# A change to a kernel

A Trainium2 kernel in Tile for eight cores. Each change is traced through the code before it is run; then its result is given, and at the end why.

## The inputs

From the reference program:

~~~python
D_MODEL = 1024
BATCH = 1
SEQ = 1024
DEPTH = 1
N_MIXERS = 2
N_LAYERS_A = (DEPTH + N_MIXERS - 1) // N_MIXERS
N_LAYERS_B = DEPTH // N_MIXERS
N_META = 16
D_RNN = D_MODEL
N_LRU_BLOCKS = 4
LRU_BLOCK = D_RNN // N_LRU_BLOCKS
CONV_WIDTH = 4
LRU_C = 8.0
HEAD_DIM = 64
N_Q_HEADS = D_MODEL // HEAD_DIM
N_KV_HEADS = 4
Q_PER_KV = N_Q_HEADS // N_KV_HEADS
WINDOW = 128
QKV_WIDTH = (N_Q_HEADS + 2 * N_KV_HEADS) * HEAD_DIM
N_BUCKETS = 32
MAX_EXACT = N_BUCKETS // 2
MAX_DISTANCE = WINDOW
N_EXPERTS = 64
TOP_K = 8
N_GROUPS = 8
TOPK_GROUPS = 4
D_EXPERT = 256
D_SHARED = 256
ROUTED_SCALE = 2.5
EXPERT_BLOCK = 256
ALPHA = (2 * DEPTH) ** 0.25
BETA = (8 * DEPTH) ** -0.25
LN_EPS = 1e-5
kernel_name = "hybrid_rglru_swa_sink_moe_deepnorm"
_drawn_inputs = setup_float32
def setup_float32(seed: int = 0) -> dict:
    key = jax.random.key(0)
    ks = jax.random.split(key, 24)
    f32 = jnp.float32
    nrm = lambda k, s, sc: jax.random.normal(k, s, f32) * sc
    u = jax.random.uniform(ks[8], (N_LAYERS_A, D_RNN), f32, minval=0.9, maxval=0.999)
    s8 = u ** (1.0 / LRU_C)
    a_param = jnp.log(s8) - jnp.log1p(-s8)
    return {
        "x": nrm(ks[0], (BATCH, SEQ, D_MODEL), 1.0),
        "meta_tokens": nrm(ks[1], (N_META, D_MODEL), 1.0),
        "rg_w_in": nrm(ks[2], (N_LAYERS_A, D_MODEL, 2 * D_RNN), D_MODEL ** -0.5),
        "rg_b_in": nrm(ks[3], (N_LAYERS_A, 2 * D_RNN), 0.01),
        "rg_conv_w": nrm(ks[4], (N_LAYERS_A, CONV_WIDTH, D_RNN), CONV_WIDTH ** -0.5),
        "rg_conv_b": nrm(ks[5], (N_LAYERS_A, D_RNN), 0.01),
        "rg_w_gates": nrm(ks[6], (N_LAYERS_A, N_LRU_BLOCKS, LRU_BLOCK, 2 * LRU_BLOCK), LRU_BLOCK ** -0.5),
        "rg_b_gates": nrm(ks[7], (N_LAYERS_A, N_LRU_BLOCKS, 2 * LRU_BLOCK), 0.01),
        "rg_a_param": a_param,
        "rg_w_out": nrm(ks[9], (N_LAYERS_A, D_RNN, D_MODEL), D_RNN ** -0.5 * BETA),
        "attn_w_qkv": nrm(ks[10], (N_LAYERS_B, D_MODEL, QKV_WIDTH), D_MODEL ** -0.5),
        "attn_sinks": nrm(ks[11], (N_LAYERS_B, N_Q_HEADS), 1.0),
        "attn_w_o": nrm(ks[12], (N_LAYERS_B, N_Q_HEADS * HEAD_DIM, D_MODEL), (N_Q_HEADS * HEAD_DIM) ** -0.5 * BETA),
        "rel_bias_table": nrm(ks[13], (N_BUCKETS, N_Q_HEADS), 0.5),
        "ln_gain": 1.0 + nrm(ks[14], (DEPTH, 2, D_MODEL), 0.02),
        "ln_bias": nrm(ks[15], (DEPTH, 2, D_MODEL), 0.02),
        "router_w": nrm(ks[16], (DEPTH, D_MODEL, N_EXPERTS), D_MODEL ** -0.5),
        "router_bias": nrm(ks[17], (DEPTH, N_EXPERTS), 0.01),
        "expert_w_gu": nrm(ks[18], (DEPTH, N_EXPERTS, D_MODEL, 2 * D_EXPERT), D_MODEL ** -0.5),
        "expert_w_down": nrm(ks[19], (DEPTH, N_EXPERTS, D_EXPERT, D_MODEL), D_EXPERT ** -0.5 * BETA),
        "shared_w_gu": nrm(ks[20], (DEPTH, D_MODEL, 2 * D_SHARED), D_MODEL ** -0.5),
        "shared_w_down": nrm(ks[21], (DEPTH, D_SHARED, D_MODEL), D_SHARED ** -0.5 * BETA),
    }
def setup_float32(seed=0):
    import zlib
    import numpy as np
    out = dict(_drawn_inputs(seed))
    spreads = {}
    factors = {'rg_b_gates': 16.76}
    for name, (base, spread) in spreads.items():
        noise = np.random.default_rng([zlib.crc32(name.encode()), seed]).standard_normal(out[name].shape)
        drawn = base * np.exp(spread * noise) if base else spread * noise
        out[name] = __import__('jax').numpy.asarray(drawn.astype(out[name].dtype))
    for name, factor in factors.items():
        out[name] = (out[name] * factor).astype(out[name].dtype)
    return out
def setup_inputs():
    return {k: jnp.asarray(v).astype(jnp.bfloat16) for k, v in setup_float32(0).items()}
~~~

## The kernel

This version passes the check below. Parts that the changes do not touch are left out, as marked.

~~~python
import concourse.bass as bass
from concourse.ap import dram_disjoint_views
from concourse import mybir
from concourse.libnrt import PhysicalAddress, get_dma_mask_from_physical, logical_to_physical_core_id
F16 = mybir.dt.float16
F32 = mybir.dt.float32
BF = mybir.dt.bfloat16
I32 = mybir.dt.int32
AF = mybir.ActivationFunctionType
OP = mybir.AluOpType
AX = mybir.AxisListType
P = 128
D = 1024
KD = 8
NC = 8
# ... lines 16 to 20 left out
EL = 8
# ... lines 22 to 33 left out
GROUPS = [list(range(8))]
# ... lines 35 to 44 left out
def kernel(tc, ins, outs):
# ... lines 46 to 52 left out
    class Ordered:
# ... lines 54 to 57 left out
        def __getattr__(self, op):
            f = getattr(self.eng, op)
            def call(*a_, **k_):
                i_ = f(*a_, **k_)
# ... lines 62 to 68 left out
    PE, DV, AC, GP = Ordered(nc.tensor), Ordered(nc.vector), Ordered(nc.scalar), Ordered(nc.gpsimd)
    def bulk_dma(o, i, window=4, gate=None):
        ins_ = nc.sync.dma_start(out=o, in_=i)
        if gate is not None:
            tc.add_manual_dep(ins_.ins, gate.ins.name, SYNC, reason="bulk gate")
        bulk.append(ins_)
        if len(bulk) > window:
            tc.add_manual_dep(ins_.ins, bulk[-1 - window].ins.name, SYNC, reason="bulk window")
        return ins_
    with (
        tc.tile_pool(name="const", bufs=1) as cp,
        tc.tile_pool(name="wts", bufs=1) as wp,
        tc.tile_pool(name="dram", bufs=1, space=bass.MemoryType.DRAM) as dr,
        tc.tile_pool(name="ps", bufs=1, space=bass.MemoryType.PSUM) as pp,
    ):
        def bank(shape, tag, dt=F32):
            return pp.tile(shape, dt, name="bank_" + tag, tag=tag, bufs=BANKS[tag])
        zero = cp.tile([P, D], BF, name="zero")
# ... lines 87 to 93 left out
        nc.vector.tensor_scalar(out=iota1[:], in0=iota_i[:], scalar1=1.0, scalar2=None, op0=OP.add)
# ... lines 95 to 98 left out
        ident = cp.tile([P, P], BF, name="ident")
        nc.vector.tensor_scalar(out=ident[:], in0=iota[:, 0:P], scalar1=pidx[:, 0:1], scalar2=None, op0=OP.is_equal)
# ... lines 101 to 103 left out
        h1all = dr.tile([1024, D], BF, name="h1all")
        acc = dr.tile([1024, D], BF, name="acc")
        hown = cp.tile([P, D], BF, name="hown")
        h1b = cp.tile([P, D], BF, name="h1b")
        lnp1 = cp.tile([P, 2, D], BF, name="lnp1")
        rb = cp.tile([P, 64], BF, name="rb")
        rw = cp.tile([P, KD, 64], BF, name="rw")
        wout = wp.tile([P, KD, D], BF, name="wout", tag="wo")
        gu_all = wp.tile([P, EL, KD, 512], BF, name="gu_all")
        dn_all = wp.tile([P, EL, 2, D], BF, name="dn_all")
        PAY = 2 * P + 4
        zsa = wp.tile([P, NC, 2 * P], BF, name="zsa", tag="sdn")
        zra = wp.tile([P, NC, 2 * P], BF, name="zra", tag="ln2")
        zrb = wp.tile([P, NC, PAY], BF, name="zrb", tag="sgu")
        lb = cp.tile([33, D], BF, name="lb")
        lq = cp.tile([4, 2, 256], BF, name="lq")
        sel4 = cp.tile([4, P], BF, name="sel4")
        perm = cp.tile([P, P], BF, name="perm")
        pavg = cp.tile([P, P], F32, name="pavg")
        exp4 = cp.tile([32, P], BF, name="exp4")
        gq = cp.tile([P, 2, 256], F32, name="gq")
        epst = cp.tile([P, 1], F32, name="epst")
        nc.gpsimd.memset(epst[:], EPS)
# ... lines 127 to 129 left out
        nc.gpsimd.tensor_scalar(out=identA[:], in0=ident[:], scalar1=AHI, scalar2=None, op0=OP.mult)
        identB = cp.tile([P, P], BF, name="identB")
        nc.gpsimd.tensor_scalar(out=identB[:], in0=ident[:], scalar1=ALO, scalar2=None, op0=OP.mult)
        GS = cp.tile([P, 2, 64], F32, name="GS")
        rbh = cp.tile([P, 64], F32, name="rbh")
        G = cp.tile([P, KD, 64], F32, name="G")
# ... lines 136 to 143 left out
        with pa_pool as pa:
            x = ins["x"][0]
            xs = gu_all[:, 6].rearrange("p k f -> p (k f)").rearrange("p (t d) -> p t d", d=D)
            zsb = pa.tile([P, NC, PAY], BF, name="zsb")
            xm = pa.tile([2 * PRE, D], BF, name="xm")
            win = gu_all[:, 7]
# ... lines 150 to 152 left out
            pid = nc.sync.partition_id()
# ... lines 154 to 162 left out
            for t in range(2):
                nc.scalar.dma_start(out=prowb[2 * t:2 * t + 2, :], in_=rows2(bin2[1 - t, bass.ds(pida // 2 * 256, 256)]))
            pidv = nc.vector.partition_id()
            pidp = nc.gpsimd.partition_id()
            blk = pid // 2
            half = pid % 2
            wv = ins["rg_w_in"][0].rearrange("(k p) f -> p k f", p=P)
            for i in range(3):
                bulk_dma(xs[:, i, :], x[bass.ds(half * HALF + i * P, P), :], **big)
            for q in range(2):
                bulk_dma(win[:, 4 * q:4 * q + 4, 0:2 * P], wv[:, 4 * q:4 * q + 4, bass.ds(blk * 256 + 1024, 256)], **big)
            bulk_dma(rw[:], ins["router_w"][0].rearrange("(k p) e -> p k e", p=P), **big)
            bulk_dma(xs[:, 3, :], x[bass.ds(half * HALF + 3 * P, P), :], **big)
            bulk_dma(wg[:], ins["rg_w_gates"][0, 0].rearrange("(k p) f -> p k f", p=P), **big)
            bulk_dma(win[:, :, 2 * P:], wv[:, :, bass.ds(blk * 256, 256)], **big)
            nc.scalar.dma_start(out=prow2[0:8, :], in_=rows2(ins["ln_gain"][0, 0]))
            nc.scalar.dma_start(out=prow2[8:16, :], in_=rows2(ins["ln_bias"][0, 0]))
            pre = [AC.preload_act_table_set("natural_log_exp_and_others")]
            bulk_dma(hown[:], x[bass.ds(half * HALF + pid // 2 * P, P), :], **big)
            wov = ins["rg_w_out"][0].rearrange("(k p) f -> p k f", p=P)
            for q in range(8):
                bulk_dma(wout[:, q, :], wov[:, q, :])
# ... lines 185 to 190 left out
            def load_expert(e, gate=None):
                g_ = gu_all[:, e]
                gv = ins["expert_w_gu"][0, e].rearrange("(k p) f -> p k f", p=P)
                for q in range(4):
                    bulk_dma(g_[:, 2 * q:2 * q + 2], gv[:, 2 * q:2 * q + 2], gate=gate)
                dv = ins["expert_w_down"][0, e].rearrange("(k p) f -> p k f", p=P)
                for q in range(2):
                    bulk_dma(dn_all[:, e, q], dv[:, q], gate=gate)
            load_expert(0)
            load_expert(1)
            hT = pa.tile([P, KD, L], BF, name="hT")
# ... lines 202 to 212 left out
            pwm = bank([P, 512], "a")
            def warm(n):
                for _ in range(n):
                    PE.matmul(pwm[:], zero[:, 0:P], zero[:, 0:512], start=True, stop=True)
# ... lines 217 to 219 left out
            DV.tensor_copy(half1[:, 0:1], flag[:, bass.ds(pidv % 2, 1)])
            DV.tensor_scalar(out=half1[:, 1:2], in0=half1[:, 0:1], scalar1=-1.0, scalar2=1.0, op0=OP.mult, op1=OP.add)
# ... lines 222 to 224 left out
            pt = bank([P, KD, 2, PRE], "t", BF)
            for k in range(KD):
                PE.transpose(pt[:, k].rearrange("p a b -> p (a b)"), xm[:, k * P:(k + 1) * P], ident[0:2 * PRE, 0:2 * PRE])
            DV.tensor_copy(hT[:, :, 0:PRE].unsqueeze(2), pt[:, :, bass.ds(pidv % 2, 1), :])
            pst = bank([P, 36], "m", BF)
            def load_tile(i):
                pt = bank([P, KD, P], "t", BF)
                for k in range(KD):
                    PE.transpose(pt[:, k, :], xs[:, i, k * P:(k + 1) * P], ident[:])
# ... lines 234 to 241 left out
            def params_b():
                PE.transpose(pst[:, 16:20], prowb[:], ident[0:4, 0:4])
                DV.tensor_copy(prm[:, 16:20], pst[:, 16:20])
            def params_a():
                PE.transpose(pst[:, 0:16], prow[:], ident[0:16, 0:16])
                DV.tensor_copy(prm[:, 0:16], pst[:, 0:16])
                AC.activation(sp[:, 0:2], ap_, AF.Abs)
                AC.activation(sp[:, 2:4], sp[:, 0:2], AF.Exp, scale=-1.0)
                AC.activation(sp[:, 4:6], sp[:, 2:4], AF.Ln, bias=1.0)
                AC.preload_act_table_set("exp_and_others")
                for j in range(2):
                    for k in range(4):
                        DV.tensor_scalar(out=diag[:, j, k, :], in0=ident[:], scalar1=prm[:, CW + 4 * j + k:CW + 1 + 4 * j + k], scalar2=None, op0=OP.mult)
            def params_c():
                DV.tensor_scalar(out=sp[:, 6:8], in0=ap_, scalar1=-1.0, scalar2=0.0, op0=OP.mult, op1=OP.max)
                DV.tensor_tensor(out=sp[:, 8:10], in0=sp[:, 4:6], in1=sp[:, 6:8], op=OP.add)
# ... lines 258 to 261 left out
            def xr_mm(c, j, pu):
                c0, c1 = chunks[c]
                for k in range(KD):
                    PE.matmul(pu, win[:, k, j * P:(j + 1) * P], hT[:, k, c0:c1], start=k == 0, stop=k == KD - 1)
            def xr_out(c, j, pu):
                c0, c1 = chunks[c]
                DV.tensor_scalar(out=xr[:, j, 3 + c0:3 + c1], in0=pu, scalar1=prm[:, BI + j:BI + 1 + j], scalar2=None, op0=OP.add)
            def conv(c, j):
                c0, c1 = chunks[c]
                pu = bank([P, c1 - c0], "y")
                for k in range(4):
                    PE.matmul(pu[:], diag[:, j, k, :], xr[:, j, c0 + k:c1 + k], start=k == 0, stop=k == 3)
                if c == 0 and j == 0:
                    AC.activation(xc[:, j, c0:c1], pu[:], AF.Identity, bias=prm[:, CB + j:CB + 1 + j])
                else:
                    DV.tensor_scalar(out=xc[:, j, c0:c1], in0=pu[:], scalar1=prm[:, CB + j:CB + 1 + j], scalar2=None, op0=OP.add)
            def gate_mm(c, j, t):
                cs = slice(*chunks[c])
                pg = bank([P, cs.stop - cs.start], "t")
                for kk in range(2):
                    PE.matmul(pg[:], wg[:, kk, t * 256 + j * P:t * 256 + (j + 1) * P], xc[:, kk, cs], start=kk == 0, stop=kk == 1)
                dst = a if t == 1 else bx
                AC.activation(dst[:, j, cs], pg[:], AF.Tanh, scale=0.5, bias=sp[:, 12 + 2 * t + j:13 + 2 * t + j])
                if t == 1:
                    AC.activation(a[:, j, cs], a[:, j, cs], AF.Exp, scale=sp[:, 10 + j:11 + j], bias=sp[:, 10 + j:11 + j])
# ... lines 287 to 294 left out
            def root(c, js):
                cs = slice(*chunks[c])
                AC.activation(a2[:, js, cs], a2[:, js, cs], AF.Sqrt, scale=-0.25, bias=sp[:, 16:17])
            def gate_fix(c, j):
                cs = slice(*chunks[c])
                DV.scalar_tensor_tensor(out=bx[:, j, cs], in0=bx[:, j, cs], scalar=1.0, in1=xc[:, j, cs], op0=OP.add, op1=OP.mult)
                if c == 0:
                    DV.tensor_scalar(out=bx[:, j, 0:PRE], in0=bx[:, j, 0:PRE], scalar1=half1[:, 1:2], scalar2=None, op0=OP.mult)
            def cum(c, j):
                cs = slice(*chunks[c])
                if c == 0:
                    DV.tensor_tensor_scan(out=ca[:, j, cs], data0=a[:, j, cs], data1=e1[:], initial=0.0, op0=OP.mult, op1=OP.add)
# ... lines 307 to 309 left out
            def y_mm(n):
                for _ in range(n):
# ... lines 312 to 315 left out
                    if k == 0:
                        py_[j] = bank([P, HALF], "g")
                    ymm.append(PE.matmul(py_[j][:], win[:, k, (2 + j) * P:(3 + j) * P], hT[:, k, PRE:], start=k == 0, stop=k == KD - 1))
# ... lines 319 to 321 left out
            pus = [bank([P, CH], "g")[:] for _ in range(2)]
# ... lines 323 to 338 left out
            PE.transpose(pst[:, 20:36], prow2[:], ident[0:16, 0:16])
            for j in range(2):
                pu = bank([P, L - CH], "g")[:]
# ... lines 342 to 361 left out
            Wb = pa.tile([P, KD, 64], F32, name="Wb")
# ... lines 363 to 370 left out
            for j in range(2):
                AC.activation(y[:, j, :], py_[j][:], AF.Gelu_apprx_tanh, bias=prm[:, BI + 2 + j:BI + 3 + j])
            ccm = tc.collective(replica_groups=GROUPS, shared_outs=[zra[:], zrb[:]], sems=2)
            cc = ccm.__enter__()
            def payload(q0, q1, j, zt_, src, E=DV, pv=pidv):
                zq = zt_[:].rearrange("p (q h) f -> p q h f", h=2)
                return E.tensor_tensor(out=zq[:, q0:q1, bass.ds(pv % 2, 1), j * P:(j + 1) * P].rearrange("p q h t -> p q (h t)"), in0=y[:, j, q0 * P:q1 * P].rearrange("p (q t) -> p q t", t=P), in1=src[:, j, PRE + q0 * P:PRE + q1 * P].rearrange("p (q t) -> p q t", t=P), op=OP.mult)
# ... lines 378 to 380 left out
            def hscan(c, j):
                cs = slice(*chunks[c])
                DV.tensor_tensor_scan(out=hs[:, j, cs], data0=a[:, j, cs], data1=bx[:, j, cs], initial=0.0 if c == 0 else hs[:, j, CH - 1:CH], op0=OP.mult, op1=OP.add)
# ... lines 384 to 395 left out
            na = cc.remote_dma_broadcast_einops(zra[:], zsa[:], remote_sem=cc.sems[0], rearrange="R p S t -> S p R t")
            DV.tensor_copy(zsf[:, :, P:], hs[:, :, L - 1].unsqueeze(1).to_broadcast([P, NC, 2]))
            plast = payload(0, 4, 1, zsb, hs)
            nb = cc.remote_dma_broadcast_einops(zrb[:].bitcast(F32), zsf, remote_sem=cc.sems[1], rearrange="R p S t -> S p R t")
            for k in range(KD):
                DV.tensor_scalar(out=G[:, k, :], in0=rw[:, k, :], scalar1=prm[:, 20 + k:21 + k], scalar2=None, op0=OP.mult)
            GP.tensor_tensor(out=Wb[:], in0=rw[:], in1=prm[:, 28:36].unsqueeze(2).to_broadcast([P, KD, 64]), op=OP.mult)
            DV.reduce_sum(GS[:, 0, :], G[:].rearrange("p k e -> p e k"), axis=AX.X)
            DV.reduce_sum(GS[:, 1, :], Wb[:].rearrange("p k e -> p e k"), axis=AX.X)
            GP.tensor_scalar(out=rbh[:], in0=rb[:], scalar1=0.5, scalar2=None, op0=OP.add)
            po = [bank([P, 512], "g") for _ in range(2)]
            GP.tensor_copy(sel4[:].rearrange("p (t c) -> p t c", c=4), ident[0:4, 0:4].unsqueeze(1).to_broadcast([4, 32, 4]))
            GP.tensor_copy(exp4[:].rearrange("p (t c) -> p t c", c=4), ident[0:32, 0:32].unsqueeze(2).to_broadcast([32, 32, 4]))
            GP.tensor_copy(perm[:].rearrange("p (t c) -> p t c", c=4), ident[:].rearrange("p (c t) -> p t c", c=4))
            def resid(q):
                for i_, idm in enumerate((identA, identB)):
                    PE.matmul(po[q][:], idm[:], hown[:, q * 512:(q + 1) * 512], start=i_ == 0, stop=False)
            def ln_bcast():
                for i_ in range(2):
                    for q in range(2):
                        h_ = slice(32 * i_, 32 * i_ + 1)
                        pb_ = bank([P, 512], "t")
                        PE.matmul(pb_[:], onesb[h_, :], lb[h_, q * 512:(q + 1) * 512], start=True, stop=True)
                        AC.copy(lnp1[:, i_, q * 512:(q + 1) * 512], pb_[:])
            ln_bcast()
            pS = bank([P, 2, 64], "m")
# ... lines 422 to 424 left out
            PE.matmul(pS[:].rearrange("p a e -> p (a e)"), onesf[:], GS[:].rearrange("p a e -> p (a e)"), start=True, stop=True)
            cc.wait_inc(cc.sems[0], na, acquire=[zra[:]])
            cc.wait_inc(cc.sems[1], nb, acquire=[zrb[:]])
            ccm.__exit__(None, None, None)
            hin = cp.tile([P, 4, 2], F32, name="hin")
            hini = DV.tensor_scalar(out=hin[:], in0=zrb[:].bitcast(F32).rearrange("p (b h) f -> p b h f", h=2)[:, :, 0, P:], scalar1=half1[:, 0:1], scalar2=None, op0=OP.mult)
            zT = cp.tile([P, KD, P], BF, name="zT")
            za4 = zra[:].rearrange("p (b h) f -> p b h f", h=2)
            zb4 = zrb[:].rearrange("p (b h) f -> p b h f", h=2)
            for k in range(KD):
                b_, j = k // 2, k % 2
                yca = za4[:, b_, bass.ds(pidv % 2, 1), j * P:(j + 1) * P].rearrange("p h f -> p (h f)")
                yhl = zb4[:, b_, bass.ds(pidv % 2, 1), j * P:(j + 1) * P].rearrange("p h f -> p (h f)")
                DV.scalar_tensor_tensor(out=zT[:, k, :], in0=yca, scalar=hin[:, b_, j:j + 1], in1=yhl, op0=OP.mult, op1=OP.add)
            def proj(q, ks):
                for k in ks:
                    PE.matmul(po[q][:], zT[:, k, :], wout[:, k, q * 512:(q + 1) * 512], start=False, stop=k == KD - 1)
            proj(0, range(KD))
            proj(1, range(4))
            for n in range(2):
                bulk_dma(accv[:, n, :], zero[:], gate=plast)
            load_expert(2, hini)
            for n in range(2, 5):
                bulk_dma(accv[:, n, :], zero[:], gate=hini)
        with tc.tile_pool(name="pm", bufs=1) as pm, tc.tile_pool(name="pw", bufs=2) as pw:
            identf = pm.tile([P, P], F32, name="identf")
            GP.tensor_copy(identf[:], ident[:])
# ... lines 452 to 467 left out
            DV.tensor_scalar(out=tid[:], in0=iota_i[:, 0:NC], scalar1=128.0, scalar2=-NOIDX, op0=OP.mult, op1=OP.add)
            DV.tensor_scalar(out=tid[:], in0=tid[:], scalar1=pidx[:, 0:1], scalar2=None, op0=OP.add)
            DV.tensor_copy(B[:, :, :, 0], tid[:].unsqueeze(2).to_broadcast([P, NC, EL]))
            zt = pm.tile([P, D], F32, name="zt", tag="zt")
            zTf = pm.tile([P, KD, P], F32, name="zTf", tag="zTf")
            st = pm.tile([P, 2, 6], F32, name="st0")
            lnw = wp.tile([P, D], F32, name="lnw", tag="wo")
            Wr = pm.tile([P, NC, EL], F32, name="Wr")
            h1views = dram_disjoint_views(h1all[:], 2)
            h1v = [v.rearrange("(r p) d -> p r d", p=P) for v in h1views]
            ptf = [None, None]
            pl = bank([P, 64], "a")
            def z_copy(q):
                sl = slice(q * 512, (q + 1) * 512)
                AC.copy(zt[:, sl], po[q][:])
                DV.bn_stats(st[:, q, :], po[q][:])
            def z_tr(q):
                ptf[q] = bank([P, 4, P], "t")
                for k in range(4):
                    PE.transpose(ptf[q][:, k, :], zt[:, (4 * q + k) * P:(4 * q + k + 1) * P], identf[:])
                AC.copy(zTf[:, 4 * q:4 * q + 4, :], ptf[q][:])
            def logits(q):
                for k in range(4 * q, 4 * q + 4):
                    PE.matmul(pl[:], zTf[:, k, :], G[:, k, :], start=k == 0, stop=k == KD - 1)
# ... lines 492 to 494 left out
            proj(1, range(7, KD))
            z_copy(1)
            AC.copy(SC[:], pS[:])
# ... lines 498 to 501 left out
            DV.bn_aggr(mv[:, 0:2], st[:].rearrange("p a b -> p (a b)"))
            DV.tensor_scalar(out=mv[:, 3:4], in0=mv[:, 1:2], scalar1=EPS, scalar2=None, op0=OP.add)
            GP.tensor_tensor(out=mv[:, 2:3], in0=mv[:, 3:4], in1=mhalf[:], op=OP.pow)
            DV.tensor_scalar(out=mv[:, 4:5], in0=mv[:, 0:1], scalar1=-1.0, scalar2=None, op0=OP.mult)
            ccm = tc.collective(replica_groups=GROUPS, shared_outs=[*h1views, Wr[:]], sems=3)
            cc = ccm.__enter__()
            nh = []
            sl = [slice(0, 512), slice(512, D), slice(512, 768), slice(768, D)]
            def ln_a(q):
                DV.scalar_tensor_tensor(out=lnw[:, sl[q]], in0=zt[:, sl[q]], scalar=mv[:, 0:1], in1=lnp1[:, 0, sl[q]], op0=OP.subtract, op1=OP.mult)
            def ln_b(q):
                DV.scalar_tensor_tensor(out=h1b[:, sl[q]], in0=lnw[:, sl[q]], scalar=mv[:, 2:3], in1=lnp1[:, 1, sl[q]], op0=OP.mult, op1=OP.add)
            def send_h1(q):
                nh.append(cc.remote_dma_broadcast_einops(h1v[q][:, :, sl[q]], h1b[:, sl[q]], remote_sem=cc.sems[q], repeat="R p d -> S p R d"))
# ... lines 516 to 520 left out
            lgi = DV.scalar_tensor_tensor(out=lg[:, 0, :], in0=SC[:, 0, :], scalar=mv[:, 4:5], in1=pl[:], op0=OP.mult, op1=OP.add)
            DV.scalar_tensor_tensor(out=lg[:, 1, :], in0=lg[:, 0, :], scalar=mv[:, 2:3], in1=SC[:, 1, :], op0=OP.mult, op1=OP.add)
            sc = pm.tile([P, 64], F32, name="sc")
            AC.activation(sc[:], lg[:, 1, :], AF.Tanh, scale=0.5)
            ln_b(2)
            ch = pm.tile([P, 8, 8], F32, name="ch")
            chf = ch[:].rearrange("p g e -> p (g e)")
            DV.scalar_tensor_tensor(out=chf, in0=sc[:], scalar=0.5, in1=rbh[:], op0=OP.mult, op1=OP.add)
            g8 = pm.tile([P, 8, 8], F32, name="g8")
            for g in range(8):
                DV.max(g8[:, g, :], ch[:, g, :])
            DV.tensor_scalar(out=sc[:], in0=sc[:], scalar1=0.5, scalar2=0.5, op0=OP.mult, op1=OP.add)
            gs = pm.tile([P, 8], F32, name="gs")
            DV.tensor_tensor(out=gs[:], in0=g8[:, :, 0], in1=g8[:, :, 1], op=OP.add)
            t8 = pm.tile([P, 8], F32, name="t8")
            DV.max(t8[:], gs[:])
            gm = pm.tile([P, 8], F32, name="gm")
            DV.tensor_scalar(out=gm[:], in0=gs[:], scalar1=t8[:, 3:4], scalar2=-1e30, op0=OP.is_lt, op1=OP.mult)
            cm = pm.tile([P, 8, 8], F32, name="cm")
            DV.tensor_tensor(out=cm[:], in0=ch[:], in1=gm[:].unsqueeze(2).to_broadcast([P, 8, 8]), op=OP.add)
            cmf = cm[:].rearrange("p g e -> p (g e)")
            e8 = pm.tile([P, 8], F32, name="e8")
            DV.max(e8[:], cmf)
            ws = pm.tile([P, 64], F32, name="ws")
            wsum = pm.tile([P, 2], F32, name="wsum")
            DV.scalar_tensor_tensor(out=ws[:], in0=cmf, scalar=e8[:, 7:8], in1=sc[:], op0=OP.is_ge, op1=OP.mult, accum_out=wsum[:, 0:1])
            DV.tensor_scalar(out=wsum[:, 1:2], in0=wsum[:, 0:1], scalar1=1e-20, scalar2=None, op0=OP.add)
            DV.reciprocal(wsum[:, 1:2], wsum[:, 1:2])
            W = pm.tile([P, 64], F32, name="W")
            wlast = DV.tensor_scalar(out=W[:], in0=ws[:], scalar1=wsum[:, 1:2], scalar2=2.5, op0=OP.mult, op1=OP.mult)
            ln_b(3)
            pgq = bank([P, 512], "t")
            PE.matmul(pgq[:], sel4[:], lq[:].rearrange("p a d -> p (a d)"), start=True, stop=True)
# ... lines 554 to 560 stand in the diff
            for n in range(5, 8):
                bulk_dma(accv[:, n, :], zero[:], gate=lgi if n < 6 else wlast)
            send_h1(1)
            cc.wait_inc(cc.sems[0], nh[0], acquire=[h1views[0]])
# ... lines 565 to 571 stand in the diff
                for k in range(KD):
                    PE.transpose(pth[:, k, :], h1b[:, k * P:(k + 1) * P], ident[:])
                AC.copy(h1T[:], pth[:])
            ssl = pm.tile([P, FE], F32, name="ssl")
            psg_ = []
            def shared_2(ks):
                if not psg_:
                    psg_.append(bank([P, 512], "t"))
                for k in ks:
                    PE.matmul(psg_[0][:], h1T[:, k, :], sgu[:, k, :], start=k == 0, stop=k == KD - 1)
            def shared_act():
                AC.activation(ssl[:], psg_[0][:, 0:FE], AF.Silu)
                DV.tensor_tensor(out=sact[:], in0=psg_[0][:, FE:], in1=ssl[:], op=OP.mult)
            def shared_3():
                psT = bank([P, 2, P], "m", BF)
                for f in range(2):
                    PE.transpose(psT[:, f, :], sact[:, f * P:(f + 1) * P], ident[:])
                AC.copy(sactT[:], psT[:])
            sactT = pm.tile([P, 2, P], BF, name="sactT")
            hy = wp.tile([P, 2, 4, 256], BF, name="hy", tag="ln2")
            h1q = hy[:, 0]
            ysh = hy[:, 1]
            def shared_4():
                for b_ in range(2):
                    py = bank([P, 2, 256], "y")
                    for q in range(2):
                        t0 = (2 * b_ + q) * 32
                        for f in range(2):
                            for c in range(4):
                                PE.matmul(py[32 * c:32 * c + 32, q, :], sactT[:, f, t0:t0 + 32], sdn[:, f, c * 256:(c + 1) * 256], start=f == 0, stop=f == 1, tile_position=(0, 32 * c))
                    (DV.tensor_copy if b_ else AC.copy)(ysh[:, 2 * b_:2 * b_ + 2], py[:])
# ... lines 603 to 607 left out
            ppos = bank([P, 2, 64], "m")
            PE.matmul(ppos[:, 0, :], tri[:], mkf, start=True, stop=False)
            for j in range(1, NC):
                PE.matmul(ppos[:, 0, j * EL:], ones[:], mkf[:, 0:(NC - j) * EL], start=False, stop=j == NC - 1)
            for s in range(NC):
                PE.matmul(ppos[:, 1, 0:EL], ones[:], mk[:, s, :], start=s == 0, stop=s == NC - 1)
            pos = pm.tile([P, NC, EL], F16, name="pos")
            posf = pos[:].rearrange("p s e -> p (s e)")
            DV.scalar_tensor_tensor(out=posf, in0=ppos[:, 0, :], scalar=1.0, in1=mkf, op0=OP.add, op1=OP.mult)
            tot = pm.tile([P, EL], F32, name="tot")
            AC.copy(tot[:], ppos[:, 1, 0:EL])
            cx = pm.tile([P, 6, EL], F32, name="cx")
            rndi = pm.tile([P, 1], I32, name="rndi")
            def lo_counts():
                DV.tensor_scalar(out=cx[:, 0], in0=tot[:], scalar1=float(CAP), scalar2=0.0, op0=OP.subtract, op1=OP.max)
                DV.tensor_scalar(out=cx[:, 1], in0=cx[:, 0], scalar1=1.0 / P, scalar2=63.5 / P, op0=OP.mult, op1=OP.add)
                DV.tensor_scalar(out=cx[:, 1], in0=cx[:, 1], scalar1=MAGIC, scalar2=MAGIC, op0=OP.add, op1=OP.subtract)
                DV.tensor_tensor_scan(out=cx[:, 2], data0=on8[:], data1=cx[:, 1], initial=0.0, op0=OP.mult, op1=OP.add)
                DV.tensor_tensor(out=cx[:, 3], in0=cx[:, 2], in1=cx[:, 1], op=OP.subtract)
                DV.tensor_copy(rndi[:], cx[:, 2, EL - 1:EL])
            lo = dict(mt=pm.tile([P, 2], F32, name="lomt"), idx=pm.tile([P, 2], I32, name="loidx"), xgT=pm.tile([P, KD, P], BF, name="loxgT"))
            loe = pm.tile([P, 1], I32, name="loe")
            def lo_plan_a(V):
# ... lines 631 to 634 left out
                V.tensor_scalar(out=cx[:, 4], in0=cx[:, 2], scalar1=rr[:, 0:1], scalar2=None, op0=OP.is_gt)
                V.scalar_tensor_tensor(out=cx[:, 4], in0=cx[:, 3], scalar=rr[:, 0:1], in1=cx[:, 4], op0=OP.is_le, op1=OP.mult)
                V.tensor_scalar(out=cx[:, 5], in0=cx[:, 3], scalar1=rr[:, 0:1], scalar2=float(P), op0=OP.subtract, op1=OP.mult)
                V.tensor_scalar(out=cx[:, 5], in0=cx[:, 5], scalar1=-float(CAP), scalar2=None, op0=OP.add)
                me = cx[:, 4].unsqueeze(1).to_broadcast([P, NC, EL])
                V.tensor_tensor(out=t3[:, 0], in0=pos[:], in1=cx[:, 5].unsqueeze(1).to_broadcast([P, NC, EL]), op=OP.add)
                V.tensor_tensor(out=t3[:, 0], in0=t3[:, 0], in1=me, op=OP.mult)
                V.tensor_tensor(out=t3[:, 1], in0=Wr[:], in1=me, op=OP.mult)
                yield
                V.reduce_sum(val[:, :, 0], t3[:, 0], axis=AX.X)
                V.tensor_copy(Bs[:, :, 0], tid[:])
                with nc.allow_low_precision("one nonzero term"):
                    V.reduce_sum(Bs[:, :, 1], t3[:, 1], axis=AX.X)
                yield
                V.tensor_tensor(out=cx[:, 0], in0=cx[:, 4], in1=iof[:], op=OP.mult)
                V.reduce_sum(ef[:], cx[:, 0], axis=AX.X)
                V.tensor_copy(loe[:], ef[:])
                V.tensor_scalar(out=rr[:], in0=rr[:], scalar1=1.0, scalar2=None, op0=OP.add)
                val16 = pm.tile([P, NC, 1], F16, name="loval16")
                V.tensor_copy(val16[:], val[:])
                yield
                A = pw.tile([P, NC, CMAIN], F16, name="A", tag="A", bufs=2)
                V.tensor_tensor(out=A[:, :, 0:CMAIN], in0=iota1[:, 0:CMAIN].unsqueeze(1).to_broadcast([P, NC, CMAIN]), in1=val16[:].to_broadcast([P, NC, CMAIN]), op=OP.is_equal)
                lo["ab"] = A, Bs
                yield
            def lo_plan_b(A, Bs, V, T, G_):
                pmt = bank([P, 2], "m")
                for s in range(NC):
                    T.matmul(pmt[:], A[:, s, 0:CMAIN], Bs[:, s, :], start=s == 0, stop=s == NC - 1)
                V.tensor_copy(lo["mt"][:], pmt[:])
                idx = lo["idx"]
                V.tensor_scalar(out=idx[:, 0:1], in0=lo["mt"][:, 0:1], scalar1=NOIDX, scalar2=1023.0, op0=OP.add, op1=OP.min)
                V.tensor_scalar(out=idx[:, 1:2], in0=lo["mt"][:, 0:1], scalar1=NOIDX, scalar2=None, op0=OP.add)
                lo["xg"] = gather(idx)[0]
            def lo_stage1(T, S):
                pt = bank([P, KD, P], "t", BF)
                for k in range(KD):
                    T.transpose(pt[:, k, :], lo["xg"][:, k * P:(k + 1) * P], ident[:])
                for q in range(2):
                    S.copy(lo["xgT"][:, 4 * q:4 * q + 4], pt[:, 4 * q:4 * q + 4])
            def indices(mt):
                idx = pw.tile([P, 2], I32, name="idx", tag="idx", bufs=12)
                DV.tensor_scalar(out=idx[:, 0:1], in0=mt[:, 0:1], scalar1=NOIDX, scalar2=1023.0, op0=OP.add, op1=OP.min)
                DV.tensor_scalar(out=idx[:, 1:2], in0=mt[:, 0:1], scalar1=NOIDX, scalar2=None, op0=OP.add)
                return idx
            def gather(idx):
                xg = pw.tile([P, D], BF, name="xg", tag="xg", bufs=5)
                gi = GP.indirect_dma_start(out=xg[:], out_offset=None, in_=h1all[:], in_offset=bass.IndirectOffsetOnAxis(ap=idx[:, 0:1], axis=0))
# ... lines 683 to 688 left out
            def plan_mm(e, A, pmt):
                for s in range(NC):
                    PE.matmul(pmt[:, 0, :], A[:, s, :], B[:, s, e, :], start=s == 0, stop=s == NC - 1)
# ... lines 692 to 697 left out
            def ov_mm(e, O, pmt):
                j = e % 4
                r = slice(32 * j, 32 * j + 32)
                for s in range(NC):
                    PE.matmul(pmt[r, 1, :], O[:, s, :], B[:, s, e, :], start=s == 0, stop=s == NC - 1, tile_position=(0, 32 * j))
# ... lines 703 to 709 left out
            def plan_ov(q):
# ... lines 711 to 713 left out
                DV.tensor_scalar(out=tk[:, 0:1], in0=mo[q][:, 0:1], scalar1=NOIDX, scalar2=None, op0=OP.add)
                return dict(ex=[4 * q + j for j in range(4)], mt=mo[q], idx=idx, xg=xg, tk=tk)
            def stage1(b):
                pt = bank([P, KD, P], "t", BF)
                for k in range(KD):
                    PE.transpose(pt[:, k, :], b["xg"][:, k * P:(k + 1) * P], ident[:])
                xgT = pw.tile([P, KD, P], BF, name="xgT", tag="xgT", bufs=2)
                for q in range(2):
                    AC.copy(xgT[:, 4 * q:4 * q + 4], pt[:, 4 * q:4 * q + 4])
                b["xgT"] = xgT
            def wsel(w, e, k):
                return w[:, e, k] if isinstance(e, int) else w[:, bass.ds(e, 1), k].rearrange("p o f -> p (o f)")
# ... lines 726 to 729 left out
            def stage2(b, tag="g", hook=None):
                pg = bank([P, 512], tag)
                for k in range(KD):
                    if k == 4 and hook:
                        hook()
                    for e, r, kw in parts(b):
                        PE.matmul(pg[r, :], b["xgT"][:, k, r], wsel(gu_all, e, k), start=k == 0, stop=k == KD - 1, **kw)
                sl_ = pw.tile([P, FE], F32, name="sl_", tag="sl", bufs=2)
                act = pw.tile([P, FE], BF, name="act", tag="act", bufs=2)
                AC.activation(sl_[:], pg[:, 0:FE], AF.Silu)
                DV.scalar_tensor_tensor(out=act[:], in0=pg[:, FE:], scalar=b["mt"][:, 1:2], in1=sl_[:], op0=OP.mult, op1=OP.mult)
                b["act"] = act
            def dedup(b):
                idx, tk = b["idx"], b["tk"]
                ptk = bank([P, P], "m")
                PE.matmul(ptk[:], tk[:, 0:1].to_broadcast([P, P]), identf[:], start=True, stop=True)
# ... lines 746 to 748 left out
                DV.scalar_tensor_tensor(out=junk[:], in0=ptk[:], scalar=tk[:, 0:1], in1=tril[:], op0=OP.is_equal, op1=OP.mult, accum_out=tk[:, 1:2])
                DV.tensor_scalar(out=tk[:, 2:3], in0=tk[:, 1:2], scalar1=0.0, scalar2=4096.0, op0=OP.is_gt, op1=OP.mult)
                DV.tensor_tensor(out=tk[:, 3:4], in0=tk[:, 2:3], in1=tk[:, 0:1], op=OP.add)
                DV.tensor_copy(idx[:, 1:2], tk[:, 3:4])
                b["same"] = same
            def stage3a(b):
                act = b["act"]
                pa_ = bank([P, 2, P], "a", BF)
                for f in range(2):
                    PE.transpose(pa_[:, f, :], act[:, f * P:(f + 1) * P], ident[:])
# ... lines 759 to 761 left out
            def stage3b(b):
                actT = b["actT"]
                yt = pw.tile([P, D], BF, name="yt", tag="yt", bufs=3)
                for q in range(2):
                    py = bank([P, 512], "y")
                    for f in range(2):
                        for e, r, kw in parts(b):
                            PE.matmul(py[r, :], actT[:, f, r], wsel(dn_all, e, f)[:, q * 512:(q + 1) * 512], start=f == 0, stop=f == 1, **kw)
                    if q == 0:
                        DV.tensor_copy(yt[:, 0:512], py[:])
                    else:
                        AC.copy(yt[:, 512:], py[:])
# ... lines 774 to 776 left out
            def stage4(b):
                yt = b["yt"]
                yd = pw.tile([P, D], BF, name="yd", tag="yt", bufs=3)
                for q in range(2):
                    pd = bank([P, 512], "y")
                    PE.matmul(pd[:], b["same"][:], yt[:, q * 512:(q + 1) * 512], start=True, stop=True)
                    if q == 0:
                        DV.tensor_copy(yd[:, 0:512], pd[:])
                    else:
                        AC.copy(yd[:, 512:], pd[:])
                b["yt"] = yd
                scatter(b)
            def scatter(b):
                GP.indirect_dma_start(out=acc[:], out_offset=bass.IndirectOffsetOnAxis(ap=b["idx"][:, 1:2], axis=0), in_=b["yt"][:], in_offset=None, compute_op=OP.add, bounds_check=1023, oob_is_err=False)
# ... lines 791 to 804 left out
            def make(bl, cl):
                pmt = bank([P, 2, 2], "m")
                for i in bl:
                    if isinstance(order[i], int):
                        plan_mm(order[i], As[i], pmt)
                for i in cl:
                    ov_mm(order[i], Os[i], pmt)
                for i in bl:
                    if isinstance(order[i], int):
                        blocks[i] = plan_b(order[i], pmt)
                for i in cl:
                    ov_copy(order[i], pmt)
                for i in bl:
                    if not isinstance(order[i], int):
                        blocks[i] = plan_ov(int(order[i][1]))
            pwm = bank([P, 512], "y")
            make_a(0)
            make([0], [])
            g0 = make_o(0)
            make_a(1)
            make_o(1)
            for e in range(3, EL):
                load_expert(e, g0)
            warm(4)
            make([1], [0])
            make_a(2)
            make_o(2)
            warm(4)
            stage1(blocks[0])
            make([2], [1, 2])
            warm(2)
            make_a(3)
# ... lines 837 to 849 stand in the diff
                pf[q] = bank([P, 256], tag)
                for i_, idm in enumerate((identA, identB)):
                    PE.matmul(pf[q][:], idm[:], h1q[:, q, :], start=i_ == 0, stop=False)
            def pf_sh(q):
                PE.matmul(pf[q][:], perm[:], ysh[:, q, :], start=False, stop=False)
            for i in range(nb_ + 1):
                cur = blocks[run[i]] if i < nb_ else None
                prev = blocks[run[i - 1]] if i > 0 else None
                prev2 = blocks[run[i - 2]] if i > 1 else None
                nxt = blocks[run[i + 1]] if i + 1 < nb_ else None
                if cur:
                    hook = None
                    if prev2 and "same" in prev2 and i < 9:
                        hook = lambda: stage4(prev2)
                    stage2(cur, hook=hook)
                if nxt:
                    stage1(nxt)
# ... lines 867 to 879 stand in the diff
                    make_a(n)
                for n in os_.get(i, ()):
                    make_o(n)
                if i == 4:
                    lo_counts()
                    lo_gen = lo_plan_a(DV)
                if 5 <= i <= 7:
                    for _ in range(2 if i == 5 else 1):
                        next(lo_gen)
                if i == 8:
                    pf_id(0)
# ... lines 891 to 902 stand in the diff
            for o in (PE, DV, AC, GP):
                o.on = False
            nr = nc.values_load(rndi[0:1, 0:1], min_val=0, max_val=64)
            with tc.For_i(0, nr, 1) as it:
                with tc.If(it > 0):
                    for _ in lo_plan_a(nc.vector):
                        pass
                    lo_plan_b(*lo["ab"], nc.vector, nc.tensor, nc.gpsimd)
                    lo_stage1(nc.tensor, nc.scalar)
                lo["ex"] = [nc.tensor.value_load(loe[0:1, 0:1], min_val=0, max_val=EL - 1)]
                stage2(lo, "y")
                stage3a(lo)
                stage3b(lo)
            rcw = wp.tile([P, 4, NC, 256], BF, name="rcw", tag="wo")
# ... lines 917 to 970 stand in the diff
~~~

## The check

Each version is built for the chip and then run in the instruction-level simulator with its race detector on. The run must end, and the outputs must be finite and agree with the reference within bounds. A version can fail by a data race, a semaphore race, a deadlock, NaN or inf, wrong values, a read of memory that it has not written, or a refusal by the build. The simulator fills memory that was never written with NaN and refuses most reads of bytes that still belong to an earlier tile. Tile gives a tile its slot at its first write; tiles of one tag take their slots in the order in which the code first writes them, while other ready work may be reordered; a deadlock over slots is found when the kernel is built. The race detector takes semaphore waits and drains, with what follows from them, as order. Queue order serves between TensorE's matmuls and transposes, except in the row-tile case below; on another engine it does not order a compute instruction's write after an earlier compute instruction's read, whatever the distance. It also counts as data races, when nothing orders them, two engines on one PSUM bank and 32-partition quadrant, reads included; two matmuls from different row tiles of one tiling mode into one bank and quadrant; and two Pool instructions in which different Q7 cores both read or both write the same 16 partitions, the cores being counted from each operand's start partition. A wait on an engine's compute instruction covers its earlier compute instructions. Most reads of SBUF or PSUM bytes last written under another tensor's name are refused, padding included.

## Change 1, to the kernel above

~~~diff
--- before.py
+++ after.py
@@ -554,7 +554,7 @@
             AC.copy(gq[:].rearrange("p a d -> p (a d)"), pgq[:])
             ppa = bank([P, P], "t")
             PE.matmul(ppa[:], exp4[:], exp4[:], start=True, stop=True)
-            AC.mul(pavg[:], ppa[:], 0.25)
+            AC.mul(pavg[:], ppa[:], 1.0 / D)
             pwm = bank([P, 512], "a")
             warm(9)
             nw = cc.remote_dma_broadcast_einops(Wr[:], W[:].rearrange("p (s e) -> p s e", s=NC), remote_sem=cc.sems[2], rearrange="R p S e -> S p R e")
@@ -565,7 +565,7 @@
             cc.wait_inc(cc.sems[1], nh[1], acquire=[h1views[1]])
             cc.wait_inc(cc.sems[2], nw, acquire=[Wr[:]])
             ccm.__exit__(None, None, None)
-            h1T = pm.tile([P, KD, P], BF, name="h1T")
+            h1T = pm.tile([P, KD, P], BF, name="h1T", tag="h1T")
             sact = pm.tile([P, FE], BF, name="sact")
             def shared_1():
                 pth = bank([P, KD, P], "t", BF)
@@ -837,13 +837,13 @@
             make_o(3)
             sgu = wp.tile([P, KD, 512], BF, name="sgu", tag="sgu")
             sdn = wp.tile([P, 2, D], BF, name="sdn", tag="sdn")
-            bulk_dma(h1q, h1all[:].rearrange("(s q t) (c d) -> s (t c) q d", s=NC, q=4, c=4)[bass.ds(pid, 1)].rearrange("o p q d -> (o p) q d"), gate=g0)
             sgv = ins["shared_w_gu"][0].rearrange("(k p) f -> p k f", p=P)
             for q in range(4):
                 bulk_dma(sgu[:, 2 * q:2 * q + 2], sgv[:, 2 * q:2 * q + 2], gate=g0)
             sdv = ins["shared_w_down"][0].rearrange("(k p) f -> p k f", p=P)
             for q in range(2):
                 bulk_dma(sdn[:, q], sdv[:, q], gate=g0)
+            bulk_dma(h1q, h1all[:].rearrange("(s q t) (c d) -> s (t c) q d", s=NC, q=4, c=4)[bass.ds(pid, 1)].rearrange("o p q d -> (o p) q d"), gate=g0)
             nb_ = len(order)
             pf = [None] * 4
             def pf_id(q, tag="g"):
@@ -867,13 +867,15 @@
                     if len(nxt["ex"]) > 1:
                         dedup(nxt)
                 if i == 9:
-                    shared_2(range(6))
+                    shared_2(range(4))
                 if i == 8:
                     lo_plan_b(*lo["ab"], DV, PE, GP)
                 if prev and i != 9:
                     stage3b(prev)
                 if cur:
                     stage3a(cur)
+                if i == 9:
+                    shared_2(range(4, 6))
                 if bs.get(i):
                     make(bs[i], cs_.get(i, ()))
                 for n in as_.get(i, ()):
@@ -891,12 +893,11 @@
                     stage4(prev)
                     shared_1()
                     stage3b(cur)
-                if i == 9:
-                    shared_2(range(6, 8))
-                    shared_act()
-                    pf_id(1)
+            shared_2(range(6, 8))
+            shared_act()
+            pf_id(1)
+            lo_stage1(PE, AC)
             shared_3()
-            lo_stage1(PE, AC)
             shared_4()
             for q in range(2):
                 pf_sh(q)
@@ -917,54 +918,64 @@
             accs = acc[:].rearrange("(s q t) (c d) -> q (t c) s d", s=NC, q=4, c=4)
             z2 = pm.tile([P, 4, 256], F32, name="z2", tag="zt")
             pwm2 = bank([P, 512], "y")
-            st2 = pm.tile([P, 4, 6], F32, name="st2")
+            sqj = pm.tile([P, 256], BF, name="sqj")
             sv = pm.tile([P, 4, 6], F32, name="sv")
-            h2 = pm.tile([P, 4, 256], BF, name="h2", tag="zTf")
-            fin = gu_all[:, 2:4].rearrange("p a k f -> p (a k f)").rearrange("p (q r d) -> p q r d", q=4, r=NC)
+            h2 = pm.tile([P, 4, 256], BF, name="h2", tag="h1T")
+            fin01 = wp.tile([P, 2, NC, 256], BF, name="fin01", tag="sgu")
+            fin2 = wp.tile([P, NC, 256], BF, name="fin2", tag="sdn")
+            fin3 = pm.tile([P, NC, 256], BF, name="fin3", tag="zTf")
+            fin = [fin01[:, 0], fin01[:, 1], fin2[:], fin3[:]]
             nc.scalar.activation(sv[:, 0, 5:6], epst[:], AF.Sqrt)
-            ccm = tc.collective(replica_groups=GROUPS, shared_outs=[*(rcw[:, q] for q in range(4)), *(fin[:, q] for q in range(4))], sems=8)
+            ccm = tc.collective(replica_groups=GROUPS, shared_outs=[*(rcw[:, q] for q in range(4)), *fin], sems=8)
             cc = ccm.__enter__()
             ns = [cc.remote_dma_broadcast_einops(rcw[:, q], accs[q], remote_sem=cc.sems[q], rearrange="R p S d -> S p R d") for q in range(4)]
             for q in range(4):
                 cc.wait_inc(cc.sems[q], ns[q], acquire=[rcw[:, q]])
-            V = nc.vector
+            for o in (PE, DV, AC):
+                o.on, o.prev = True, None
             for q in range(2, 4):
                 pf[q] = bank([P, 256], "t")
                 for i_, idm in enumerate((identA, identB)):
-                    nc.tensor.matmul(pf[q][:], idm[:], h1q[:, q, :], start=i_ == 0, stop=False)
-                nc.tensor.matmul(pf[q][:], perm[:], ysh[:, q, :], start=False, stop=False)
+                    PE.matmul(pf[q][:], idm[:], h1q[:, q, :], start=i_ == 0, stop=False)
+                PE.matmul(pf[q][:], perm[:], ysh[:, q, :], start=False, stop=False)
             for _ in range(3):
-                nc.tensor.matmul(pwm2[:], zero[:, 0:P], zero[:, 0:512], start=True, stop=True)
+                PE.matmul(pwm2[:], zero[:, 0:P], zero[:, 0:512], start=True, stop=True)
             def sums(q):
                 for r in range(NC):
-                    nc.tensor.matmul(pf[q][:], ident[:], rcw[:, q, r, :], start=False, stop=r == NC - 1)
-                V.bn_stats(st2[:, q, :], pf[q][:])
-                V.bn_aggr(sv[:, q, 0:2], st2[:, q, :])
-                V.scalar_tensor_tensor(out=sv[:, q, 1:2], in0=sv[:, q, 0:1], scalar=sv[:, q, 0:1], in1=sv[:, q, 1:2], op0=OP.mult, op1=OP.add)
+                    PE.matmul(pf[q][:], ident[:], rcw[:, q, r, :], start=False, stop=r == NC - 1)
+            def stats(q):
+                DV.reduce_sum(sv[:, q, 0:1], pf[q][:], axis=AX.X)
+                AC.activation(sqj[:], pf[q][:], AF.Square, accum_out=sv[:, q, 1:2])
+            def agg(q):
+                pv = bank([P, 2], "m")
+                PE.matmul(pv[:], pavg[:], sv[:, q, 0:2], start=True, stop=True)
+                DV.tensor_copy(sv[:, q, 2:4], pv[:])
+                DV.scalar_tensor_tensor(out=sv[:, q, 4:5], in0=sv[:, q, 2:3], scalar=sv[:, q, 2:3], in1=sv[:, q, 3:4], op0=OP.mult, op1=OP.subtract)
+                AC.activation(sv[:, q, 5:6], sv[:, q, 4:5], AF.Sqrt, scale=-1.0, bias=epst[:])
+                DV.scalar_tensor_tensor(out=z2[:, q], in0=pf[q][:], scalar=sv[:, q, 2:3], in1=gq[:, 0], op0=OP.subtract, op1=OP.mult)
             def norm(q):
-                pv = bank([P, 2], "m")
-                nc.tensor.matmul(pv[:], pavg[:], sv[:, q, 0:2], start=True, stop=True)
-                V.tensor_copy(sv[:, q, 2:4], pv[:])
-                V.scalar_tensor_tensor(out=sv[:, q, 4:5], in0=sv[:, q, 2:3], scalar=sv[:, q, 2:3], in1=sv[:, q, 3:4], op0=OP.mult, op1=OP.subtract)
-                nc.scalar.activation(sv[:, q, 5:6], sv[:, q, 4:5], AF.Sqrt, scale=-1.0, bias=epst[:])
-                V.scalar_tensor_tensor(out=z2[:, q], in0=pf[q][:], scalar=sv[:, q, 2:3], in1=gq[:, 0], op0=OP.subtract, op1=OP.mult)
-                V.reciprocal(sv[:, q, 5:6], sv[:, q, 5:6])
-                V.scalar_tensor_tensor(out=h2[:, q], in0=z2[:, q], scalar=sv[:, q, 5:6], in1=gq[:, 1], op0=OP.mult, op1=OP.add)
+                DV.reciprocal(sv[:, q, 5:6], sv[:, q, 5:6])
+                DV.scalar_tensor_tensor(out=h2[:, q], in0=z2[:, q], scalar=sv[:, q, 5:6], in1=gq[:, 1], op0=OP.mult, op1=OP.add)
+            sums(0)
+            stats(0)
             for q in range(4):
-                sums(q)
+                agg(q)
                 norm(q)
+                if q < 3:
+                    sums(q + 1)
+                    stats(q + 1)
             for arm in tc.SwitchCoreId([mybir.EngineType.Pool], n=256):
                 lg_ = arm.logical
                 rank = lg_ % NC
                 phys = [logical_to_physical_core_id(lg_ - rank + r, arm.node_id_4 & 1, trn_type="TRN2") for r in range(NC)]
                 dst = PhysicalAddress.from_phys(phys[0])
                 for q in range(4):
-                    cc.remote_dma(fin[:, q, rank, :], h2[:, q], remote_sem=cc.sems[4 + q], pid=dst.pnc, routing_id=dst.rid, dma_engine_mask=get_dma_mask_from_physical(phys[rank], phys[0]))
+                    cc.remote_dma(fin[q][:, rank, :], h2[:, q], remote_sem=cc.sems[4 + q], pid=dst.pnc, routing_id=dst.rid, dma_engine_mask=get_dma_mask_from_physical(phys[rank], phys[0]))
                 if rank == 0:
                     for q in range(4):
-                        cc.wait_inc(cc.sems[4 + q], sum(get_dma_mask_from_physical(p_, phys[0]).bit_count() for p_ in phys), acquire=[fin[:, q]])
+                        cc.wait_inc(cc.sems[4 + q], sum(get_dma_mask_from_physical(p_, phys[0]).bit_count() for p_ in phys), acquire=[fin[q]])
             ccm.__exit__(None, None, None)
             ov = out[0].rearrange("(h b q t) (c d) -> q h (t c) b d", h=2, b=4, q=4, c=4)
             for q in range(4):
                 for h in range(2):
-                    nc.sync.dma_start(out=ov[q, h], in_=fin[:, q].rearrange("p (b h) d -> p b h d", h=2)[:, :, h, :])
+                    nc.sync.dma_start(out=ov[q, h], in_=fin[q].rearrange("p (b h) d -> p b h d", h=2)[:, :, h, :])
~~~

### Trace

1. Hunks in order.
 - (a) `pavg` scale changes from 0.25 to `1.0 / D`.
 - (b) `h1T` gets the explicit tag "h1T".
 - (c) The `h1q` bulk load moves behind the `sgu` and `sdn` loads.
 - (d) At i == 9 `shared_2(range(6))` is split into 0..3 and 4..5.
 - (e) `shared_2(range(6, 8))`, `shared_act` and `pf_id(1)` move behind the loop, and `lo_stage1` moves ahead of `shared_3`.
 - (f) The tail drops `st2`, adds `sqj`, and moves `h2` to tag "h1T".
 - (g) `fin` becomes `fin01` (tag "sgu"), `fin2` ("sdn") and `fin3` ("zTf") instead of a view of `gu_all`.
 - (h) The tail turns on the `Ordered` wrappers for PE, DV and AC, replaces bn_stats by a sum and a Square with an accumulator, and interleaves the rows.
 - (i) The remote DMA, the wait and the output DMA use `fin[q]`.

2. Is the new statistic right? `exp4` is [32, 128] with four columns per row, so `exp4.T @ exp4` is 1 within each group of four partitions. `reduce_sum` over 256 columns, summed over 4 partitions and divided by 1024, is the mean of a 1024-wide row. The Square sum over 1024 is the mean square. `sv[:, q, 4:5]` is mean² minus mean square, and Sqrt with `scale=-1.0, bias=epst` gives sqrt(var + eps). `pavg` has no other reader among the printed lines. The values close.

3. Are the new operands legal? `AC.activation(sqj[:], pf[q][:], AF.Square, accum_out=...)` reads PSUM on ScalarE and writes SBUF, with fp32 accumulation into `sv` F32. `sqj` is BF and nothing reads it. `DV.reduce_sum` has one PSUM input and an F32 output. DV and AC both read bank `pf[q]`, and two engines reading one bank and quadrant collide. Tile serializes two engines on one bank of one tensor, and `z_copy` has the same pair on `po[q]`. The `z2` read of `pf[q]` gets the same treatment. This closes.

4. Can the interleave lock? PE order is sums(0), agg(0), sums(1), agg(1), and so on. agg(0) needs stats(0), which needs only sums(0). norm(0) needs AC's Sqrt, issued in agg(0). sums(1) needs `rcw[:, 1]`, acquired earlier. pv uses tag "m", and each pv is released by its `tensor_copy`. `pf[2]` and `pf[3]` take "t" in the same order as before. DV and AC only go forwards: reduce, aggregate, normalize. `o.prev = None` restarts each chain after the For_i. The body of `call` is left out, but the printed dependencies all point backwards in program order. No cycle shows.

5. Does moving `shared_act` and `pf_id(1)` lock over banks? `psg_` is taken from "t" at i == 9 and freed by `shared_act`, still before the `lo_stage1` that takes "t" next. `pf[0]` is held from i == 8 on "g"; `pf[1]` is taken after the last `stage2` "g" bank, whose readers are that stage's Silu and product. Neither depends on later code. `shared_act` reads k = 0..7 in full: 4 + 2 + 2 matmuls, with start at 0 and stop at 7. `sact` is written before `shared_3`. `lo["xg"]` is set at i == 8. This closes.

6. Does the moved `h1q` load lock? It waits on `g0`, on the bulk entry four back, and on `zra`'s release from "ln2". `sgu` and `sdn` wait for `zrb` and `zsa`, all last used in the first collective. No later instruction is needed. This closes.

7. Do sizes fit the tags?
 - "sgu": `zrb` 8·260·2 = 4160, `sgu` 8·512·2 = 8192, `fin01` 2·8·256·2 = 8192 bytes.
 - "sdn": 4096, 4096 and 4096 bytes.
 - "zTf": 8·128·4 = 4096 and `fin3` 4096 bytes.
 - "h1T": 2048 and `h2` 4·256·2 = 2048 bytes.
 `sqj` adds 512 bytes and `st2` leaves with 96. Growth is small.

8. Do the old owners end in time? `h1T` is last read in `shared_2(range(6, 8))`, `sgu` likewise, `sdn` in `shared_4`, and `zTf` in `logits`. All precede the final collective in code order, and the new tiles come after them in tag order. `h2` is fully written by norm(0..3) before it is sent. Is a remote write into core 0 early? The tiles are listed in `shared_outs`, as `zra` and `rcw` are, and each peer sends `h2` only after all its `rcw` data arrived. No race shows.

9. Who writes the bytes of `fin` on each core? `dst = PhysicalAddress.from_phys(phys[0])` in every arm, so all eight cores send to rank 0 only. On rank 0, slots 0..7 of each `fin[q]` are written and `cc.wait_inc(..., acquire=[fin[q]])` covers them. For ranks 1 to 7 no printed line writes `fin01`, `fin2` or `fin3`, and the wait stands under `if rank == 0`.

10. Do ranks 1 to 7 read them? The closing loop `nc.sync.dma_start(out=ov[q, h], in_=fin[q]...)` stands after `ccm.__exit__`, outside the switch and with no rank condition, so every core runs it: 4·2 = 8 DMAs. Before the change, `fin` was `gu_all[:, 2:4]`, which `load_expert(2, hini)` and `load_expert(e, g0)` with e = 3 filled on every core under the name `gu_all`. The stray read on ranks 1 to 7 therefore met written bytes of its own tensor.

11. After the change, rank 3, for example, reads `fin01[:, 0]`, whose bytes were last written by `bulk_dma(sgu[:, 2 * q:2 * q + 2], ...)`; `fin2` holds `sdn`'s bytes and `fin3` holds `zTf`'s, written by `AC.copy(zTf...)`. The check refuses most reads of bytes last written under another tensor's name. Could listing in `shared_outs` count as a write? No printed line shows that: `zra`, `zrb`, `h1views`, `Wr` and `rcw` are really filled by broadcast on every core, so they say nothing about an unfilled output.

12. Weighing. The arithmetic, tags, banks and order close. The fault left is the unconditional output read of `fin[q]` on seven cores where the new tiles are never written. It depends on no schedule, and it comes at the end of the run, where no other fault was found before it. The forecast is a refused read of an earlier tile's bytes; the remaining doubt is whether the collective marks its outputs as owned and written.

Verdict before the run: it reads memory that it has not written, or goes out of bounds (chance of passing: 30 in 100).

### Result

The version read memory that it had not written, or went out of bounds.

~~~text
concourse.bass_interp.WorkerFailure: Worker process crashed during simulation: 2 (exit code 1), 3 (exit code 1), 4 (exit code 1), 5 (exit code 1), 6 (exit code 1), 7 (exit code 1), 8 (exit code 1)
Worker 2 raised RuntimeError: Attempt to read data for sbuf tensor fin01_1816 (id: 235) accessed memory that's potentially conflicting with
- sgu_881 (line 838, id: 126)
(The other workers' errors are in this exception's `raised`, and on stderr.)
~~~

## Trying a fix

Steps 9 to 11 found it. Workers 2 to 8 are ranks 1 to 7; `fin01_1816` (id 235) lies on bytes of `sgu_881` (line 838, id 126). All three new tiles need a local write before the collective; that keeps the placement and every core's output DMAs.

~~~diff
--- before.py
+++ after.py
@@ -926,4 +926,6 @@
             fin3 = pm.tile([P, NC, 256], BF, name="fin3", tag="zTf")
             fin = [fin01[:, 0], fin01[:, 1], fin2[:], fin3[:]]
+            for f_ in (fin01, fin2, fin3):
+                nc.vector.memset(f_[:], 0.0)
             nc.scalar.activation(sv[:, 0, 5:6], epst[:], AF.Sqrt)
             ccm = tc.collective(replica_groups=GROUPS, shared_outs=[*(rcw[:, q] for q in range(4)), *fin], sems=8)
~~~

The three memsets cover the 16 KiB per partition that the closing loop reads, so ranks 1 to 7 read zeros under the right names. No space is added, and the slots' old users end earlier. The risk is rank 0, where a peer's write must follow the memset; the collective had to order such writes after local uses of `gu_all` before. A fault hidden behind the crash, or in the values, remains possible. Chance of passing: 84 in 100.

The patched version passed the check.

The run confirms that local writes under the new names close the refusal and that no later fault shows; the patched version was not run on a chip. The patch only quiets the check: it puts zeros under the new names, but ranks 1 to 7 still copy to `out` bytes that are no result, as the kernel did before the change, and what rank 0 receives is the same. "All three new tiles need a local write" is too wide: only ranks 1 to 7 need it, and rank 0 overwrites its zeros. It adds three memsets on every core; a rank condition on the closing loop is another place.

## Why change 1 failed

The deciding rule comes from the check: most reads of SBUF or PSUM bytes last written under another tensor's name are refused. Listing a buffer in `shared_outs` does not write it on a core that receives nothing.

Before the change, `fin` was a view of `gu_all[:, 2:4]`, which `load_expert` had filled on every core under its own name.

On a chip the bytes exist and the DMA would copy stale data on those cores, while rank 0's reads wait for its counts. The code thus points to an objection of the checker only; not run on a chip.

The trace in hindsight. The forecast was right, by the real cause; steps 9 to 11 decided it. The result settles step 12's doubt whether the collective marks `shared_outs` as written: for a core that receives nothing it does not. Step 11's cases of `fin2` and `fin3` were not reached in the message; the patched version writes them too, so no run shows them failing alone.

Recounted: 8·260·2 = 4160, 8·512·2 = 8192, 8·128·4 = 4096, 4·256·2 = 2048; these hold. Step 4 rested partly on the left-out body of `call`. Step 8 says too much: a declared wait holds this core's later accesses of its own `acquire` buffer and not every later send, so the send of `h2[:, q]` needs `norm(q)` and with it `rcw[:, q]`, and the printed code does not make it follow all four `norm` calls or all the `rcw` data. Step 6 is loose: `zra` and `zrb` are last read by the `zT` products, after that collective's `ccm.__exit__`. Neither slip bears on the failure.

To carry over. When a receive buffer changes from a view of a locally filled tile to a fresh tile, check on every core, not only the receiving rank, that each read of it finds bytes written under the new name.
